# A change to a kernel

A Trainium2 kernel in raw Bass. Each change is traced through the code before it is run; then its result is given, and at the end why.

## The inputs

From the reference program:

~~~python
D_MODEL = 1024
BATCH = 1
SEQ = 512
DEPTH = 1
DEC_BATCH = 8
DEC_SEQ = 16
PAST_LEN = 128
CHUNK = 64
Q_BLOCK = 128
N_MIXERS = 2
SB_HEADS = 16
SB_HEAD_DIM = D_MODEL // SB_HEADS
RW_HEAD_DIM = 64
RW_HEADS = D_MODEL // RW_HEAD_DIM
DECAY_LORA = 64
AAA_LORA = 64
GATE_LORA = 160
N_EXPERTS = 16
N_GROUPS = 4
EXPERTS_PER_GROUP = N_EXPERTS // N_GROUPS
TOP_K = 2
D_EXPERT = 512
NORM_EPS = 1e-6
LNX_EPS = 64e-5
kernel_name = 'hybrid_stickbreak_rwkv7_grouped_moe_stream_step'
_drawn_inputs = setup_inputs
def setup_inputs(seed: int = 0) -> dict:
    key = jax.random.key(seed)
    ks = iter(jax.random.split(key, 48))
    f32 = jnp.float32
    nrm = lambda shape, scale: jax.random.normal(next(ks), shape, f32) * scale
    D = D_MODEL
    return {
        'x_prompt': nrm((BATCH, SEQ, D), 1.0),
        'x_sample': nrm((DEC_BATCH, DEC_SEQ, D), 1.0),
        'cache_sb_k': nrm((DEC_BATCH, PAST_LEN, SB_HEADS, SB_HEAD_DIM), 1.0),
        'cache_sb_v': nrm((DEC_BATCH, PAST_LEN, SB_HEADS, SB_HEAD_DIM), 1.0),
        'state_rw_wkv': nrm((DEC_BATCH, RW_HEADS, RW_HEAD_DIM, RW_HEAD_DIM), 0.5),
        'state_rw_shift': nrm((DEC_BATCH, 1, D), 1.0),
        'c_prompt': nrm((BATCH, D), 1.0),
        'c_sample': nrm((DEC_BATCH, D), 1.0),
        'ada_w': nrm((DEPTH, D, 6 * D), 0.5 * D ** -0.5),
        'ada_b': nrm((DEPTH, 6 * D), 0.02),
        'norm_mix_g': 1.0 + nrm((DEPTH, D), 0.02),
        'norm_ffn_g': 1.0 + nrm((DEPTH, D), 0.02),
        'final_norm_g': 1.0 + nrm((D,), 0.02),
        'sb_w_qkv': nrm((D, 3 * D), D ** -0.5),
        'sb_w_o': nrm((D, D), D ** -0.5),
        'rw_mu': jax.random.uniform(next(ks), (6, D), f32, 0.0, 1.0),
        'rw_w_r': nrm((D, D), D ** -0.5),
        'rw_w_k': nrm((D, D), D ** -0.5),
        'rw_w_v': nrm((D, D), D ** -0.5),
        'rw_w0': jax.random.uniform(next(ks), (D,), f32, -5.0, 0.0),
        'rw_w1': nrm((D, DECAY_LORA), D ** -0.5),
        'rw_w2': nrm((DECAY_LORA, D), 0.5 * DECAY_LORA ** -0.5),
        'rw_a0': nrm((D,), 0.3),
        'rw_a1': nrm((D, AAA_LORA), D ** -0.5),
        'rw_a2': nrm((AAA_LORA, D), 0.5 * AAA_LORA ** -0.5),
        'rw_g1': nrm((D, GATE_LORA), D ** -0.5),
        'rw_g2': nrm((GATE_LORA, D), GATE_LORA ** -0.5),
        'rw_k_k': 0.85 + nrm((D,), 0.02),
        'rw_k_a': 1.0 + nrm((D,), 0.02),
        'rw_r_k': nrm((RW_HEADS, RW_HEAD_DIM), 0.1),
        'rw_lnx_g': 1.0 + nrm((D,), 0.02),
        'rw_lnx_b': nrm((D,), 0.02),
        'rw_w_o': nrm((D, D), D ** -0.5),
        'router_w': nrm((D, N_EXPERTS), D ** -0.5),
        'router_bias': nrm((N_EXPERTS,), 0.01),
        'exp_w_gate': nrm((DEPTH, N_EXPERTS, D, D_EXPERT), D ** -0.5),
        'exp_w_up': nrm((DEPTH, N_EXPERTS, D, D_EXPERT), D ** -0.5),
        'exp_w_down': nrm((DEPTH, N_EXPERTS, D_EXPERT, D), D_EXPERT ** -0.5),
    }
def setup_inputs(seed=0):
    import zlib
    import numpy as np
    out = dict(_drawn_inputs(seed))
    spreads = {}
    factors = {'norm_mix_g': 3.01, 'final_norm_g': 2.883}
    for name, (base, spread) in spreads.items():
        noise = np.random.default_rng([zlib.crc32(name.encode()), seed]).standard_normal(out[name].shape)
        drawn = base * np.exp(spread * noise) if base else spread * noise
        out[name] = __import__('jax').numpy.asarray(drawn.astype(out[name].dtype))
    for name, factor in factors.items():
        out[name] = (out[name] * factor).astype(out[name].dtype)
    return out
~~~

## The kernel

This version passes the check below. Parts that the changes do not touch are left out, as marked.

~~~python
from contextlib import ExitStack
import concourse.bass as bass
from concourse import mybir
F32 = mybir.dt.float32
I32 = mybir.dt.int32
BF16 = mybir.dt.bfloat16
F32R = mybir.dt.float32r
ALU = mybir.AluOpType
ACT = mybir.ActivationFunctionType
AX_X = mybir.AxisListType.X
P = 128
D = 1024
KD = D // P
SEQ = 512
NS = 8
SS = 16
# ... lines 17 to 20 left out
NTP = SEQ // P
# ... lines 22 to 24 left out
NPAIR = H // 2
CW = 32
NG4 = P // CW
ADW = 512
# ... lines 29 to 32 left out
FE = 512
# ... lines 34 to 40 left out
def build(nc, io, ctx):
    def sb(name, shape, dt=F32, c=ctx):
        return c.enter_context(nc.sbuf_tensor(name, shape, dt))
    def next_place():
        return -(-nc.sbuf_base // 32) * 32
    def sem(name):
        return ctx.enter_context(nc.semaphore(name))
# ... lines 48 to 50 left out
    ident = sb("ident", [P, P])
# ... lines 52 to 67 left out
    mod_rows = sb("mod_rows", [P, 8, ADW], c=phase_a)
# ... lines 69 to 96 left out
    ZC = 6 * 512
    ZH = ZC // 2
    ew_at = next_place()
    ew_t = sb("ew_t", [P, ZC], c=phase_a)
    ew_a = sb("ew_a", [P, ZC], c=phase_a)
    ew_w = sb("ew_w", [P, ZC], c=phase_a)
    rows_lo = nc.alloc_sbuf_tensor_at("rows_lo", [P, 6, ADW], F32R, offset=mod_rows_at, align_bytes=32)
    rows_hi = nc.alloc_sbuf_tensor_at("rows_hi", [P, 6, ADW], F32R, offset=ew_at, align_bytes=32)
    ada_w11 = nc.alloc_sbuf_tensor_at("ada_w11", [P, KD, ADW], F32, offset=h_T_at, align_bytes=32)
    ada_w3 = nc.alloc_sbuf_tensor_at("ada_w3", [P, KD, ADW], F32, offset=ew_at + 4 * (ZC + 2 * D), align_bytes=32)
    c_rows = mod_rows[:, 6:8, :].rearrange("p a n -> p (a n)")
    c_tmp = mod_rows[:, 4:6, :].rearrange("p a n -> p (a n)")
    in_rows = v_T[0:64, 0:P]
    xs = [ew_t[:, 0:1024], ew_t[:, 1024:2048], ew_t[:, 2048:3072], ew_a[:, 0:1024], ew_a[:, 1024:2048]]
# ... lines 111 to 176 left out
    UK = KD // RING
# ... lines 178 to 211 left out
    z = ctx.enter_context(nc.psum_tensor("z", [P, ZC], F32))
    fill_ps = ctx.enter_context(nc.psum_tensor("fill_ps", [P, 2, 512], F32))
    turned_pick = z[:, 2048:2048 + NT * P]
    def zb(b, a=0, e=512):
        return z[:, 512 * b + a:512 * b + e]
    def backwards(buf, first, n):
        return bass.AP(tensor=buf, offset=first + n - 1, ap=[[ZC, P], [-1, n]])
    Q_ROWS = (896, 0, 512, 1024)
    PAST_ROWS = 256
    SEGMENTS = ((1024, 512), (512, 384), (896, P), (0, 256), (256, 256))
    K_ROWS = (0, 512, 1024, 896)
    SELF_T, PAST_T = 1280, 1408
    TURNS = tuple((K_ROWS[kb] + P * (qt - kb), Q_ROWS[qt] + P * kb) for kb in range(NTP) for qt in range(kb, NTP)) \
# ... lines 225 to 265 left out
    mod_T_mm = sem("mod_T_mm")
    ada_mm = sem("ada_mm")
    ada_kept = sem("ada_kept")
    z_ready = sem("z_ready")
    fill_ready = sem("fill_ready")
    fill_kept = sem("fill_kept")
    ada11_loaded = sem("ada11_loaded")
    hidden_set = sem("hidden_set")
    left_ready = sem("left_ready")
# ... lines 275 to 280 stand in the diff
    wT_kept = sem("wT_kept")
    o_ready = sem("o_ready")
    o_kept = sem("o_kept")
    rows_loaded = sem("rows_loaded")
    exp_loaded = [sem(f"{c}_loaded") for c in ("gate", "up", "down")]
    x_slot_loaded = sem("x_slot_loaded")
    second_loaded = sem("second_loaded")
    last_down_loaded = sem("last_down_loaded")
    y_slot_stored = sem("y_slot_stored")
# ... lines 290 to 297 left out
    rows_hi_ready = sem("rows_hi_ready")
    rows_lo_ready = sem("rows_lo_ready")
# ... lines 300 to 356 left out
    def phase_b_sync(sp):
        sp.wait_ge(ada_kept, 4 + NPAIR)
        sp.dma_start(mod_rows[BIAS_ROW:BIAS_ROW + 1, :, :].rearrange("p a n -> p (a n)"),
# ... lines 360 to 396 left out
        first = next_of(0)
        sp.wait_ge(lo_ready, RING)
        fetch_over(0, 0, *first)
        sp.wait_ge(lo_ready, 2 * RING)
        fetch_over(1, 0, *first)
# ... lines 402 to 411 left out
        before = next_of(m, -1)
# ... lines 413 to 428 left out
        for i, t in enumerate(TILES):
            sp.wait_ge(y_ready, i + 1)
            dst = yp_v[:, t, :] if t < NTP else ys_v
            sp.dma_start(dst, early_y[:, t, :]).then_inc(y_stored, 16)
        sp.wait_ge(y_stored, 16 * NT)
    def load_expert(sp, i, e, b, cond):
        more = {} if cond is None else {"cond": cond}
        dst = exp_w[:, bass.ds(b, 1), i * 4096:(i + 1) * 4096].rearrange("p b (k f) -> p b k f", f=(FE, FE, D)[i])
        src = io[("exp_w_gate", "exp_w_up", "exp_w_down")[i]][0].rearrange("e (p k) f -> p e k f", p=P)
        sp.dma_start(dst, src[:, bass.ds(e, 1)], **more).then_inc(exp_loaded[i], 16)
    def load_down(sp, e, cond, ks, done):
        dst = exp_w[:, bass.ds(e % 2, 1), 8192 + ks[0] * D:8192 + ks[0] * D + len(ks) * D].rearrange("p b (k f) -> p b k f", f=D)
        src = io["exp_w_down"][0].rearrange("e (p k) f -> p e k f", p=P)
        sp.dma_start(dst, src[:, bass.ds(e, 1), ks[0]:ks[0] + len(ks)], cond=cond).then_inc(done, 16)
# ... lines 443 to 446 left out
    def hi_unit(act, b, u):
        act.activation(w_hi[:, u % RING, :].unsqueeze(1), raw_unit(b, u), ACT.Copy).then_inc(hi_ready, 1)
    def lo_unit(dve, b, u):
        dve.tensor_tensor(w_lo[:, u % RING, :].unsqueeze(1), raw_unit(b, u), w_hi[:, u % RING, :].bitcast(F32).unsqueeze(1),
                          ALU.subtract).then_inc(lo_ready, 1)
# ... lines 452 to 455 left out
    def phase_b_pool(pool):
# ... lines 457 to 490 left out
        for i, first in enumerate((-2.0 * P, -1.0 * P, -2.0 * P - 1.0)):
# ... lines 492 to 509 left out
        for t in range(NT):
            pool.tensor_scalar(last_pick[:, t, :], lane_f[:, :], last_at[:, t:t + 1], last_gate[:, t:t + 1],
                               ALU.is_equal, ALU.mult).then_inc(pick_ready, 1)
# ... lines 513 to 534 left out
    def rms(act, src, dst, done, count):
        act.activation(sq_tmp[:, :], src, ACT.Square, accum_out=dst).then_inc(sq_ready, 1)
        act.wait_ge(sq_ready, count)
        act.activation(dst, dst, ACT.Sqrt, scale=1.0 / D, bias=eps1[:, 0:1]).then_inc(done, 1)
    def phase_b_act(act):
        act.wait_ge(wo_loaded[1], 16)
        for r, dst in ((1, gate1), (3, shift2)):
            act.wait_ge(rows_mm, r + 1)
            act.activation(dst[:, 1, :], pair_ps(r), ACT.Copy).then_inc(rows_kept_act, 1)
        for k in range(NPAIR):
# ... lines 545 to 548 left out
            act.activation(wo_hi[:, k, :], w_o[:, k, D // 2:D], ACT.Copy).then_inc(wo_hi_ready, 1)
        last = NT - 1
# ... lines 551 to 553 left out
        def keep_h2T(u):
            act.wait_ge(h2T_mm, u + 1)
            act.activation(h_T[:, :, u * P:(u + 1) * P], turned_h2(u).rearrange("p (k c) -> p k c", c=P),
                           ACT.Copy).then_inc(h2T_kept, 1)
        def keep_logits(u):
# ... lines 559 to 561 left out
            act.activation(logits_T[:, :], fill_ps[:, 1, 0:P], ACT.Copy).then_inc(route_kept, 1)
        act.wait_ge(proj_added, NT)
        act.activation(sq_tmp[:, 0:D // 2], x_tok[:, last, 0:D // 2], ACT.Square,
                       accum_out=std2[:, last:NT]).then_inc(sq_ready, 1)
# ... lines 566 to 577 left out
        act.activation(sq_tmp[:, D // 2:D], x_tok[:, last, D // 2:D], ACT.Square,
                       accum_out=std2[:, last:NT]).then_inc(sq_ready, 1)
        act.wait_ge(sq_ready, 2 * NT + 1)
        act.activation(std2[:, last:NT], std2[:, last:NT], ACT.Sqrt, scale=1.0 / D, bias=rstd[:, last:NT]).then_inc(std2_ready, 1)
# ... lines 582 to 584 left out
        for i in range(2):
# ... lines 586 to 588 left out
            act.activation(h_T[:, 4 * i:4 * i + 4, last * P:NT * P],
                           turned_h2(last)[:, 512 * i:512 * i + 512].rearrange("p (k c) -> p k c", c=P),
                           ACT.Copy).then_inc(h2T_kept, 1)
        keep_logits(last)
        act.wait_ge(logits_ready, NT)
        act.activation(s_e[:, :, :], fill_ps[:, 0, 0:NT * NE].rearrange("p (t e) -> p t e", e=NE), ACT.Exp,
                       scale=-1.0).then_inc(sig_exp, 1)
        for r in (6, 7):
            act.wait_ge(rows_mm, r + 1)
            act.activation(gate2[:, r - 6, :], pair_ps(r), ACT.Copy).then_inc(rows_kept_act, 1)
# ... lines 599 to 601 left out
        for c in range(2):
            act.wait_ge(first_mm, c + 1)
            act.activation(x_first[:, 512 * c:512 * c + 512], zb(2 + c), ACT.Copy).then_inc(first_kept, 1)
        act.wait_ge(x_slotT_mm, 1)
        act.activation(x_slotT_hi[:, :, :], z[:, 2048:3072].rearrange("p (k c) -> p k c", c=P),
                       ACT.Copy).then_inc(x_hi_ready, 1)
# ... lines 608 to 610 left out
        act.activation(zero_a[:, :], eps1[:, :], ACT.Sigmoid).then_inc(table_set, 1)
        act.wait_ge(table_set, 2)
        act.activation(zero_a[:, :], eps1[:, :], ACT.Copy).then_inc(y_slot_kept, 1)
        act.wait_ge(y_slot_kept, 1)
        def this_up(j):
# ... lines 616 to 629 left out
            act.activation(sig[:, :], zb(0), ACT.Sigmoid).then_inc(gate_sig, 1)
        def last_down(j):
# ... lines 632 to 634 left out
            act.activation(hidT_hi[:, :, :], fill_ps[:, 0, 0:KS * P].rearrange("p (k c) -> p k c", c=P),
                           ACT.Copy).then_inc(hidT_hi_ready, 1)
# ... lines 637 to 639 left out
        def next_x_hi(j):
            act.wait_ge(x_slotT_mm, j + 2)
            act.wait_ge(unit_used, units_before(j) + 2 * RING)
            act.activation(x_slotT_hi[:, :, :], z[:, 2048:3072].rearrange("p (k c) -> p k c", c=P),
                           ACT.Copy).then_inc(x_hi_ready, 1)
# ... lines 645 to 653 left out
        def keep_y(j):
            act.wait_ge(down_ready, j + 1)
            act.wait_ge(y_slot_stored, 16 * (j + 1))
            act.activation(y_slot[:, :], z[:, 1024:2048], ACT.Copy).then_inc(y_slot_kept, 1)
# ... lines 658 to 664 left out
        with act.Fori(1, m + 1) as j:
            act.wait_ge(table_set, j + 1)
            act.activation(zero_a[:, :], eps1[:, :], ACT.Sigmoid).then_inc(table_set, 1)
# ... lines 668 to 673 left out
        act.activation(zero_a[:, :], eps1[:, :], ACT.Sigmoid).then_inc(table_set, 1)
# ... lines 675 to 683 left out
        act.activation(sig[:, :], zb(0), ACT.Sigmoid).then_inc(gate_sig, 1)
        act.wait_ge(pick_turned, 1)
        act.activation(last_pick_T[:, :], turned_pick, ACT.Copy).then_inc(pick_kept, 1)
# ... lines 687 to 690 left out
        for i, c in enumerate((1, 0)):
            if i:
                act.wait_ge(last_y_kept, 1)
            act.activation(y_slot[:, 512 * c:512 * c + 512], zb(2 + c), ACT.Copy).then_inc(last_y_plain, 1)
# ... lines 695 to 697 left out
    def rest_of_wo(dve, c, k):
        cols = slice(c * D // 2, (c + 1) * D // 2)
        dve.wait_ge(wo_hi_ready, c * NPAIR + k + 1)
        dve.tensor_tensor(wo_lo[:, k, cols], w_o[:, k, cols], wo_hi[:, k, :].bitcast(F32),
                          ALU.subtract).then_inc(wo_lo_ready, 1)
    def keep_rows(dve, rs):
        for r in rs:
            kind, part = r // 2, r % 2
            dve.wait_ge(rows_mm, r + 1)
            if kind == 2:
                dve.wait_ge(rows_loaded, 48)
                dve.scalar_tensor_tensor(out=scale2[:, part, :], in0=pair_ps(r), scalar=1.0, in1=g_ffn[:, :],
                                         op0=ALU.add, op1=ALU.mult).then_inc(rows_kept, 1)
            else:
                dst = {0: gate1, 1: shift2}[kind]
                dve.tensor_copy(dst[:, part, :], pair_ps(r)).then_inc(rows_kept, 1)
    def add_projected(dve, q):
        c, t = divmod(q, NT)
        cols = slice(c * D // 2, (c + 1) * D // 2)
# ... lines 717 to 722 left out
        dve.tensor_tensor(tmp[:, cols], proj_ps(q), gate1[:, t // NTP, cols], ALU.mult).then_inc(proj_kept, 1)
        dve.wait_ge(proj_kept, q + 1)
        dve.tensor_tensor(x_tok[:, t, cols], x_tok[:, t, cols], tmp[:, cols], ALU.add).then_inc(proj_added, 1)
    def phase_b_dve(dve):
# ... lines 727 to 737 left out
        def normed(u, halves):
# ... lines 739 to 742 left out
            for cols in [slice(n * i, n * i + n) for i in range(halves)]:
                step(dve.scalar_tensor_tensor(out=h2_tok[:, u, cols], in0=x_tok[:, u, cols], scalar=rstd[:, u:u + 1],
                                              in1=scale2[:, part, cols], op0=ALU.mult, op1=ALU.mult))
                dve.tensor_tensor(h2_tok[:, u, cols], h2_tok[:, u, cols], shift2[:, part, cols], ALU.add).then_inc(h2_ready, 1)
# ... lines 747 to 830 left out
        dve.tensor_tensor(x_slotT_lo[:, :, :], z[:, 2048:3072].rearrange("p (k c) -> p k c", c=P),
                          x_slotT_hi[:, :, :].bitcast(F32), ALU.subtract).then_inc(x_slotT_kept, 1)
# ... lines 833 to 835 left out
        def gate_of(r, src):
            step(dve.tensor_tensor(r_tmp[:, :, :], src[:, :, :], row_f[:, :, r:r + 1].to_broadcast([P, NT, NE]), ALU.is_equal))
            step(dve.tensor_tensor(r_tmp[:, :, :], r_tmp[:, :, :], s_e[:, :, :], ALU.mult))
# ... lines 839 to 842 left out
        step(dve.tensor_tensor(s_e[:, :, :], s_e[:, :, :], tok1[:, :].unsqueeze(2).to_broadcast([P, NT, NE]), ALU.mult))
        gate_of(0, sel)
        def keep_slotT(j):
            rows_T = z[:, 2048:3072].rearrange("p (k c) -> p k c", c=P)
            dve.wait_ge(x_hi_ready, j + 1)
            dve.tensor_tensor(x_slotT_lo[:, :, :], rows_T, x_slotT_hi[:, :, :].bitcast(F32),
                              ALU.subtract).then_inc(x_slotT_kept, 1)
# ... lines 850 to 859 left out
        def keep_split_hidT(j):
            whole = fill_ps[:, 0, :].rearrange("p (k c) -> p k c", c=P)
            dve.wait_ge(hidT_hi_ready, j + 1)
            dve.tensor_copy(hidT[:, KS:KF, :], whole[:, KS:KF, :])
            dve.tensor_tensor(hidT_lo[:, :, :], whole[:, 0:KS, :], hidT_hi[:, :, :].bitcast(F32),
                              ALU.subtract).then_inc(hidT_kept, 1)
        def keep_hidT(j):
            dve.wait_ge(hidT_mm, j + 1)
            dve.tensor_copy(hidT[:, :, :], fill_ps[:, 0, :].rearrange("p (k c) -> p k c", c=P)).then_inc(hidT_kept, 1)
        def gate_by_sig(j):
            dve.wait_ge(gate_sig, j + 1)
            dve.tensor_tensor(sig[:, :], sig[:, :], zb(0), ALU.mult).then_inc(sig_step, 1)
        def keep_hid(j):
            dve.wait_ge(sig_step, j + 1)
            dve.wait_ge(unit_used, units_before(j) + 2 * RING)
            dve.tensor_tensor(hid[:, :], sig[:, :], zb(1), ALU.mult).then_inc(hid_ready, 1)
# ... lines 876 to 900 left out
        def gated_y(buf, t, r, done):
            dve.wait_ge((early_gathered, gathered)[r][t], 16)
            dve.scalar_tensor_tensor(out=buf[:, t, :], in0=buf[:, t, :], scalar=gates12[:, t, r:r + 1],
                                     in1=gate2[:, t // NTP, :], op0=ALU.mult, op1=ALU.mult).then_inc(done, 1)
# ... lines 905 to 913 left out
        def finish(i):
# ... lines 915 to 917 left out
            dve.scalar_tensor_tensor(out=early_y[:, t, :], in0=last_ps(i) if i else x_tok[:, t, :], scalar=rstd[:, t:t + 1],
                                     in1=g_fin, op0=ALU.mult, op1=ALU.mult).then_inc(y_ready, 1)
# ... lines 920 to 936 left out
        for c in range(2):
            if c:
                dve.wait_ge(last_y_plain, 1)
            dve.tensor_tensor(y_last[:, 512 * c:512 * c + 512], zb(2 + c), gate2[:, 0, 512 * c:512 * c + 512],
                              ALU.mult).then_inc(last_y_kept, 1)
# ... lines 942 to 947 left out
        dve.tensor_tensor(late_y[:, NT - 1, :], last_ps(0), gate2[:, 1, :], ALU.mult).then_inc(sample_step, 1)
# ... lines 949 to 962 left out
    def proj_ps(q):
        return fill_ps[:, q, :] if q < 2 else zb(q % 4)
    def project_out(pe, q, ks=range(NPAIR)):
        def acc(lhsT, rhs, start=False, stop=False):
            return pe.matmul(proj_ps(q), lhsT, rhs, start=start, stop=stop, skip_group_check=True)
        c, t = divmod(q, NT)
        if 2 <= q < 4:
            pe.wait_ge(rows_kept_act, 2)
        elif 4 <= q < 6:
            pe.wait_ge(rows_kept, 4)
        elif q >= 6:
            pe.wait_ge(proj_kept, q - 3)
        toks = slice(t * P, (t + 1) * P)
        for k in ks:
            if t == 0:
                pe.wait_ge(wo_lo_ready, c * NPAIR + k + 1)
                if c == 0:
                    pe.wait_ge(o_lo_ready, k + 1)
            acc(o_hi[:, k, toks], wo_hi[:, k, :], start=(k == 0))
            acc(o_hi[:, k, toks], wo_lo[:, k, 512 * c:512 * c + 512])
            mm = acc(o_lo[:, k, toks], wo_hi[:, k, :], stop=(k == NPAIR - 1))
            if q == NT - 1 and k < NPAIR - 1:
                mm.then_inc(wo_used, 1)
        if NPAIR - 1 in ks:
            mm.then_inc(proj_ready, 1)
    def turned_h2(u):
        return z[:, 0:1024] if u == NT - 1 else z[:, 2048:3072]
    def last_ps(i):
        if i == 2:
            return fill_ps[:, :, :].rearrange("p a n -> p (a n)")
        b = (0, 4, None, 2, 0)[i]
        return z[:, 512 * b:512 * b + 1024]
    def phase_b_pe(pe):
        def acc(out, lhsT, rhs, start=False, stop=False):
            return pe.matmul(out, lhsT, rhs, start=start, stop=stop, skip_group_check=True)
        def spread(r):
            kind, part = r // 2, r % 2
            for c in range(2):
                j, out = 2 * kind + c, pair_ps(r)[:, 512 * c:512 * c + 512]
                if kind < 3:
                    pe.wait_ge(rows_lo_ready, j + 1)
                    acc(out, sel_tok_r[:, part, :], rows_hi[:, j, :], start=True)
                    mm = acc(out, sel_tok_r[:, part, :], rows_lo[:, j, :], stop=True)
                else:
                    mm = acc(out, sel_tok_r[:, part, :].bitcast(F32), mod_rows[:, j, :], start=True, stop=True)
            mm.then_inc(rows_mm, 1)
        pe.wait_ge(ada_kept, 4 + NPAIR)
        pe.wait_ge(bias_loaded, 16)
# ... lines 1011 to 1018 stand in the diff
        spread(3)
        project_out(pe, 0, range(NPAIR - 2, NPAIR))
        project_out(pe, 1, range(NPAIR - 2, NPAIR))
        pe.wait_ge(rows_kept_act, 1)
        spread(4)
        pe.wait_ge(rows_kept, 2)
        spread(5)
        def turn_h2(u, ks=range(KD)):
# ... lines 1027 to 1033 left out
            for k in ks:
                mm = pe.transpose(turned_h2(u)[:, k * P:(k + 1) * P], h2_tok[:, u, k * P:(k + 1) * P], ident[:, :])
            mm.then_inc(h2T_mm, 1)
        def route(u):
# ... lines 1038 to 1040 left out
            for k in range(KD):
# ... lines 1042 to 1044 left out
                mm = acc(fill_ps[CW * g:CW * g + CW, 1, 0:P], router_w[:, k, :],
                         h_T[:, k, u * P:(u + 1) * P], start=(k < NG4), stop=(k >= NG4))
            mm.then_inc(route_mm, 1)
        def sum_route(u):
            pe.wait_ge(route_kept, u + 1)
            acc(fill_ps[:, 0, NE * u:NE * (u + 1)], logits_T[:, :], expert_sel[:, :],
                start=(u == 0), stop=True).then_inc(logits_ready, 1)
        for q in range(2, NT + 3):
            project_out(pe, q)
        turn_h2(0)
        project_out(pe, NT + 3)
        turn_h2(1)
        route(0)
        project_out(pe, NT + 4, range(4))
# ... lines 1059 to 1061 left out
        project_out(pe, NT + 4, range(4, NPAIR))
# ... lines 1063 to 1076 left out
        for t in range(NT + 1):
            for u in range(min(t, NT - 1) + 1):
                mm = acc(fill_ps[:, 1, NE * t:NE * (t + 1)], before_b[:, :] if u == t else ones_b[:, :],
                         chosen_b[:, u, :], start=(t == 0), stop=(u == min(t, NT - 1)))
        mm.then_inc(places_mm, 1)
        def turn_slot(src):
            for k in range(KD):
                mm = pe.transpose(z[:, 2048 + k * P:2048 + (k + 1) * P], src[:, :].rearrange("p (c k) -> p k c", k=KD)[:, k, :],
                                  ident[:, :])
            mm.then_inc(x_slotT_mm, 1)
        pe.wait_ge(rows_kept_act, 4)
        for c in range(2):
            for t in range(NT):
                pe.wait_ge(first_ready, t + 1)
                mm = acc(zb(2 + c), first_pick[:, t, :], h2_tok[:, t, 512 * c:512 * c + 512], start=(t == 0), stop=(t == NT - 1))
# ... lines 1092 to 1094 left out
        def half_in(j, i, us=range(RING)):
            for u in us:
                pe.wait_ge(lo_ready, units_before(j) + i * RING + u + 1)
                ks = range(UK * u, UK * (u + 1))
                for k in ks:
                    cols = slice((k - UK * u) * FE, (k - UK * u + 1) * FE)
                    acc(zb(i), x_slotT_hi[:, k, :], w_hi[:, u, cols], start=(k == 0))
                    acc(zb(i), x_slotT_hi[:, k, :], w_lo[:, u, cols])
                if i == 0 and u == 0:
                    pe.wait_ge(x_slotT_kept, j + 1)
                for k in ks:
                    cols = slice((k - UK * u) * FE, (k - UK * u + 1) * FE)
                    mm = acc(zb(i), x_slotT_lo[:, k, :], w_hi[:, u, cols], stop=(k == KD - 1))
                mm.then_inc(unit_used, 1)
        def turn_hid(j):
            pe.wait_ge(hid_ready, j + 2)
            for k in range(KF):
                mm = pe.transpose(fill_ps[:, 0, k * P:(k + 1) * P], hid[:, :].rearrange("p (c k) -> p k c", k=KF)[:, k, :], ident[:, :])
# ... lines 1113 to 1116 left out
        def split_out(j):
# ... lines 1118 to 1121 left out
            for k in range(KS):
                pe.wait_ge(lo_ready, units_before(j) + 2 * RING + k + 1)
                for c in range(2):
                    cols = slice(c * 512, c * 512 + 512)
                    acc(zb(2 + c), hidT_hi[:, k, :], w_hi[:, k, cols], start=(k == 0))
                    acc(zb(2 + c), hidT_hi[:, k, :], w_lo[:, k, cols])
                    mm = acc(zb(2 + c), hidT_lo[:, k, :], w_hi[:, k, cols])
                mm.then_inc(unit_used, 1)
            for k in range(KS, KF):
                for c in range(2):
                    mm = acc(zb(2 + c), hidT[:, k, :],
                             exp_w[:, bass.ds(b, 1), 8192 + k * D + c * 512:8192 + k * D + (c + 1) * 512], stop=(k == KF - 1))
            mm.then_inc(down_ready, 1)
        def out(j):
# ... lines 1136 to 1139 left out
            for c in range(2):
                for k in range(KF):
                    mm = acc(zb(2 + c), hidT[:, k, :],
# ... lines 1143 to 1162 left out
        for t in range(NT):
            pe.wait_ge(pick_ready, t + 1)
            mm = pe.transpose(turned_pick[:, t * P:(t + 1) * P], last_pick[:, t, :], ident[:, :])
# ... lines 1166 to 1176 left out
        def last_rows(i):
# ... lines 1178 to 1180 left out
            for c in (0, 1) if i else (1, 0):
                cols = slice(512 * c, 512 * c + 512)
# ... lines 1183 to 1186 left out
                mm = acc(last_ps(i)[:, cols], last_pick_T[:, t * P:(t + 1) * P], (y_last if i else y_slot)[:, cols],
                         start=True, stop=(i == 0))
            return mm
        def other_rows(i):
# ... lines 1191 to 1195 left out
            for src in (x_tok, late_y) if i < 3 else (x_tok,):
                for c in range(2):
                    cols = slice(512 * c, 512 * c + 512)
                    mm = acc(last_ps(i)[:, cols], ident[:, :], src[:, TILES[i], cols], stop=(src is not x_tok or i >= 3))
# ... lines 1200 to 1216 left out
    def _(sp):
# ... lines 1218 to 1226 left out
        def load_pair(p, first):
            if not first:
# ... lines 1229 to 1231 left out
            if not first:
# ... lines 1233 to 1243 left out
        sp.wait_ge(ada_mm, 1)
# ... lines 1245 to 1247 left out
        def serve_pair(p, more, last_loads=False):
# ... lines 1249 to 1251 left out
            if more:
                load_pair(p + 2, False)
            if last_loads:
                sp.wait_ge(fill_ready, (NPAIR - 1) * FILLS + 4)
                sp.dma_start(w_o[:, :, 0:D // 2], wo_v[:, :, 0:D // 2]).then_inc(wo_loaded[0], 16)
                sp.dma_start(ada_w11[:, :, :], ada_v[:, :, 11 * ADW:12 * ADW]).then_inc(ada11_loaded, 16)
# ... lines 1258 to 1260 left out
            if not last_loads:
                sp.wait_ge(ada_mm, p + 5)
# ... lines 1263 to 1269 left out
    def _(pool):
        pool.memset(ident[:, :], 0.0).then_inc(consts_set, 1)
# ... lines 1272 to 1279 left out
        pool.affine_select(out=ident[:, :], in_=ident[:, :], compare_op=ALU.not_equal, fill=1.0, base=0,
# ... lines 1281 to 1289 left out
            pool.affine_select(out=sel_tok[:, 1, :], in_=sel_tok[:, 1, :], compare_op=ALU.not_equal, fill=1.0,
                               base=-CW * g - 1, pattern=[[-1, NS], [0, SS]],
                               channel_multiplier=1).then_inc(consts_set, 1)
        pool.wait_ge(consts_set, 10 + 3 * NG4)
        pool.affine_select(out=sel_tok[:, :, :], in_=sel_tok[:, :, :], compare_op=ALU.not_equal, fill=1.0,
                           base=-BIAS_ROW, pattern=[[0, 2], [0, P]], channel_multiplier=1).then_inc(consts_set, 1)
        pool.affine_select(out=hidden[:, 3, :], in_=hidden[:, 3, :], compare_op=ALU.is_gt, fill=HIDDEN, base=0,
                           pattern=[[-1, P]], channel_multiplier=1).then_inc(hidden_set, 1)
        pool.wait_ge(hidden_set, 1)
# ... lines 1299 to 1306 stand in the diff
        act.wait_ge(c_loaded, 80)
        act.activation(c_tmp[0:NC, :], c_rows[0:NC, :], ACT.Sigmoid).then_inc(silu_sig, 1)
        act.wait_ge(x_loaded, 32)
        for t in range(NT):
            act.activation(x_sq, x_tok[:, t, :], ACT.Square, accum_out=rstd[:, t:t + 1]).then_inc(sq_ready, 1)
            act.wait_ge(sq_ready, t + 1)
        act.wait_ge(consts_set, 8)
        act.activation(rstd[:, :], rstd[:, :], ACT.Sqrt, scale=1.0 / D, bias=eps1[:, 0:1]).then_inc(std_ready, 1)
        for t in range(NT):
            act.wait_ge(rstd_ready, 1)
            act.activation(xs[t], x_tok[:, t, :], ACT.Copy, scale=rstd[:, t:t + 1]).then_inc(xs_ready, 1)
        def split_w(p, cs=range(3)):
            for c in cs:
                act.wait_ge(wqkv_loaded[c], 16 * (p + 1))
                act.activation(wp_hi[:, c], w_pair[:, c], ACT.Copy).then_inc(wp_hi_ready, 1)
        act.wait_ge(ada_mm, 3)
        split_w(0, [0])
        for k in range(KD):
            act.wait_ge(hT_ready, k + 1)
            act.activation(h_hi[:, k, 0:SEQ], h_T[:, k, 0:SEQ], ACT.Copy).then_inc(h_hi_ready, 1)
        split_w(0, [1, 2])
        act.wait_ge(hT_ready, KD + 2 * KD)
        act.activation(h_hi[:, :, SEQ:TOK], h_T[:, :, SEQ:TOK], ACT.Copy).then_inc(h_hi_ready, 1)
        split_w(1)
        act.preload_act_table(ACT.Sigmoid)
        def attend(p, split, last=False):
            heads = (slice(0, ZH), slice(ZH, ZC))
            def round_o(ks):
                for k in ks:
                    act.activation(o_hi[:, k, :], o_T[:, k, :], ACT.Copy).then_inc(o_hi_ready, 1)
            def round_wo(ks):
                for k in ks:
                    act.activation(wo_hi[:, k, :], w_o[:, k, 0:D // 2], ACT.Copy).then_inc(wo_hi_ready, 1)
# ... lines 1340 to 1358 stand in the diff
                round_wo((NPAIR - 2, NPAIR - 1))
                act.wait_ge(bias_loaded, 16)
                for j in range(6):
                    act.activation(rows_hi[:, j, :], mod_rows[:, j, :], ACT.Copy).then_inc(rows_hi_ready, 1)
            act.wait_ge(o_ready, p + 1)
            act.activation(o_T[:, bass.ds(p, 1), 0:SEQ], zb(0).unsqueeze(1), ACT.Copy)
            act.activation(o_T[:, bass.ds(p, 1), SEQ:TOK], zb(1, 0, P).unsqueeze(1), ACT.Copy).then_inc(o_kept, 1)
            if split:
                split_w(p + 2)
            if last:
                for k in (NPAIR - 2, NPAIR - 1):
                    act.wait_ge(o_kept, k + 2)
                    act.activation(o_hi[:, k, :], o_T[:, k, :], ACT.Copy).then_inc(o_hi_ready, 1)
# ... lines 1372 to 1374 left out
        attend(NPAIR - 1, False, last=True)
        phase_b_act(act)
    @block.vector
    def _(dve):
        dve.wait_ge(silu_sig, 1)
        dve.tensor_tensor(c_rows[0:NC, :], c_rows[0:NC, :], c_tmp[0:NC, :], ALU.mult).then_inc(silu_ready, 1)
        dve.wait_ge(setup_T, 1)
        dve.wait_ge(consts_set, 8)
        dve.tensor_copy(c_T[:, :, 0:NC], fill_ps[:, 0, 0:KD * NC].rearrange("p (k c) -> p k c", c=NC)).then_inc(setup_T_used, 1)
        dve.tensor_copy(ada_bT[:, :], fill_ps[:, 0, 128:128 + 6 * KD]).then_inc(setup_T_used, 1)
        dve.tensor_copy(norm_gT[:, :], fill_ps[:, 0, 128 + 6 * KD:128 + 8 * KD]).then_inc(setup_T_used, 1)
        dve.wait_ge(consts_set, 10)
        dve.tensor_copy(ident_b[:, :], ident[:, :]).then_inc(ident_b_ready, 1)
        dve.wait_ge(std_ready, 1)
        dve.reciprocal(rstd[:, :], rstd[:, :]).then_inc(rstd_ready, 1)
        for j in range(4):
            dve.wait_ge(ada_mm, j + 1)
            dve.tensor_copy(mod_rows[:, j, :], fill_ps[:, 1, :]).then_inc(ada_kept, 1)
        dve.wait_ge(mod_T_mm, 1)
        dve.tensor_tensor(mod_T[:, :, :], fill_ps[:, 0, 0:2 * KD * NC].rearrange("p (k c) -> p k c", c=NC),
                          ada_bT[:, 0:2 * KD].unsqueeze(2).to_broadcast([P, 2 * KD, NC]), ALU.add).then_inc(small_dve, 1)
        dve.wait_ge(small_dve, 1)
        dve.scalar_tensor_tensor(out=scale_T[:, :, :], in0=mod_T[:, KD:2 * KD, :], scalar=1.0,
                                 in1=norm_gT[:, 0:KD].unsqueeze(2).to_broadcast([P, KD, NC]),
                                 op0=ALU.add, op1=ALU.mult).then_inc(modT_ready, 1)
        dve.wait_ge(modT_ready, 1)
        def split_w(p, cs=range(3)):
            for c in cs:
                dve.wait_ge(wp_hi_ready, 3 * p + c + 1)
                dve.tensor_tensor(wp_lo[:, c], w_pair[:, c], wp_hi[:, c].bitcast(F32), ALU.subtract).then_inc(wp_lo_ready, 1)
        for k in range(KD + 1):
            if k < KD:
                dve.wait_ge(xsT_ready, k + 1)
                dve.tensor_scalar(h_T[:, k, 0:SEQ], zb(k % 6), scale_T[:, k, 0:1], mod_T[:, k, 0:1],
                                  ALU.mult, ALU.add).then_inc(hT_ready, 1)
            if k == 1:
                split_w(0, [0])
            if k >= 1:
                dve.wait_ge(h_hi_ready, k)
                dve.tensor_tensor(h_lo[:, k - 1, 0:SEQ], h_T[:, k - 1, 0:SEQ], h_hi[:, k - 1, 0:SEQ].bitcast(F32),
                                  ALU.subtract).then_inc(h_lo_ready, 1)
        split_w(0, [1, 2])
        def keep(p, f):
            dve.wait_ge(fill_ready, p * FILLS + fill_place(f) + 1)
            src = zb(4) if f == 8 else fill_ps[:, f % 2, :]
            blocks = src.rearrange("p (s k) -> p s k", k=P)
            if f == 0:
                ins = dve.tensor_scalar(q_T[:, 0:SEQ], src, SCALE, None, ALU.mult)
            elif f == 1:
                ins = dve.tensor_copy(k_T[:, 0:SEQ], src)
            elif f == 2:
                ins = dve.tensor_copy(v_T[:, :], src)
# ... lines 1427 to 1436 left out
            elif f == 8:
                dve.tensor_scalar(q_T[:, SEQ:TOK], src[:, 0:P], SCALE, None, ALU.mult)
                for e in range(2):
                    cols = src[:, 0:P].rearrange("p (g e i) -> p g e i", e=2, i=SS)[:, :, e, :]
                    dst = q_eo[:, e, :].rearrange("p (g e i) -> p g e i", e=2, i=SS)[:, :, e, :]
                    dve.tensor_scalar(dst, cols, SCALE, None, ALU.mult)
                ins = dve.tensor_copy(k_T[:, SEQ:TOK], src[:, P:2 * P])
            ins.then_inc(fill_kept, 1)
        keep(0, 0)
        for a in range(2):
            ks = slice(4 * a, 4 * a + 4)
            hs = h_T[:, ks, SEQ:TOK]
            dve.wait_ge(xsT_ready, KD + 1 + a)
            for k in range(4 * a, 4 * a + 4):
                hv = h_T[:, k, SEQ:TOK].rearrange("p (s q) -> p s q", q=SS)
                src = zb(2 + a, 128 * (k % 4), 128 * (k % 4) + 128).rearrange("p (s q) -> p s q", q=SS)
                dve.tensor_tensor(hv, src, scale_T[:, k, 1:NC].unsqueeze(2).to_broadcast([P, NS, SS]),
                                  ALU.mult).then_inc(hT_ready, 1)
# ... lines 1455 to 1458 left out
                              ALU.add).then_inc(hT_ready, 1)
        dve.wait_ge(h_hi_ready, KD + 1)
        dve.tensor_tensor(h_lo[:, :, SEQ:TOK], h_T[:, :, SEQ:TOK], h_hi[:, :, SEQ:TOK].bitcast(F32),
                          ALU.subtract).then_inc(h_lo_ready, 1)
        def keep_slice(p, src):
            dve.wait_ge(ada_mm, p + 5)
            dve.tensor_copy(mod_rows[:, bass.ds(p, 1), :], src.unsqueeze(1)).then_inc(ada_kept, 1)
        def rest_of_o(k):
            dve.wait_ge(o_hi_ready, k + 1)
# ... lines 1468 to 1475 stand in the diff
                ins.then_inc(scanned, 1)
            def weigh(h):
# ... lines 1478 to 1492 stand in the diff
            if more:
                for f in (2, 3, 4, 5, 8):
                    keep(p + 1, f)
                dve.wait_ge(kv_stored, 64 * (p + 1))
                dve.wait_ge(o_ready, p + 1)
                for f in (6, 7):
# ... lines 1499 to 1513 stand in the diff
            keep(0, f)
        dve.tensor_copy(zero_f[:, :], eps1[:, :]).then_inc(o_kept, 1)
        split_w(1)
        dve.wait_ge(consts_set, 11 + 3 * NG4)
        dve.tensor_copy(sel_tok_r[:, :, :], sel_tok[:, :, :]).then_inc(sel_ready, 1)
        with dve.Fori(0, NPAIR - 2) as p:
            attend(p, True, True)
        attend(NPAIR - 2, True, False)
        attend(NPAIR - 1, False, False)
        phase_b_dve(dve)
    @block.tensor
    def _(pe):
        def ada_slice(src, out):
            for k in range(KD):
                g = k % NG4
                mm = pe.matmul(out[CW * g:CW * g + CW, :], c_T[:, k, :], src[:, k, :],
                               start=(k < NG4), stop=(k >= NG4), skip_group_check=True)
            return mm
        def transposes(srcs, out):
            for i, s in enumerate(srcs):
                mm = pe.transpose(out[:, i * P:(i + 1) * P], s, ident[:, :])
# ... lines 1535 to 1538 left out
        for k in range(KD):
            pe.transpose(fill_ps[:, 0, k * NC:(k + 1) * NC], c_rows[0:NC, k * P:(k + 1) * P], ident[0:NC, 0:NC])
        pe.transpose(fill_ps[:, 0, 128:128 + 64], in_rows, ident[0:64, 0:64]).then_inc(setup_T, 1)
        def slice_by_channel(j):
            pe.wait_ge(ada_kept, j + 1)
            for k in range(4 * j, 4 * j + 4):
                mm = pe.matmul(fill_ps[:, 0, k * NC:(k + 1) * NC], mod_rows[:, j, (k % 4) * P:(k % 4 + 1) * P],
# ... lines 1546 to 1548 left out
        for j in range(4):
            pe.wait_ge(ada_loaded[j], 16)
            if j >= 1:
                pe.wait_ge(ada_kept, j)
            ada_slice(ada_w[:, j] if j < 3 else ada_w3, fill_ps[:, 1, :]).then_inc(ada_mm, 1)
            if j >= 1:
                slice_by_channel(j - 1)
            if j in (1, 2):
                pe.wait_ge(xs_ready, NT)
                for k in range(3 * j - 3, 3 * j):
                    transposes([xs[t][:, k * P:(k + 1) * P] for t in range(NTP)], zb(k)).then_inc(xsT_ready, 1)
        slice_by_channel(3).then_inc(mod_T_mm, 1)
        for k in (6, 7):
            pe.wait_ge(hT_ready, k - 5)
            transposes([xs[t][:, k * P:(k + 1) * P] for t in range(NTP)], zb(k % 6)).then_inc(xsT_ready, 1)
        def project(p, f, first=False):
            out = fill_ps[:, f % 2, :]
            if f == 0 and not first:
                pe.wait_ge(fill_kept, p * FILLS - 1)
            elif f == 1 and not first:
                pe.wait_ge(fill_kept, p * FILLS)
            elif f == 8:
                out = zb(4)
                if not first:
# ... lines 1573 to 1576 left out
            if f < 3:
                pe.wait_ge(wp_lo_ready, 3 * p + f + 1)
                for k in range(KD):
                    if first and f == 0:
# ... lines 1581 to 1585 left out
            elif f == 3:
                if first:
# ... lines 1588 to 1596 left out
            elif f < 8:
                src = (k_T, v_T)[f - 6]
                mm = transposes([src[:, t * P:(t + 1) * P] for t in range(NTP)], out)
# ... lines 1600 to 1606 left out
        def scores(p):
            pe.wait_ge(fill_kept, p * FILLS + 7)
            pe.wait_ge(o_kept, p + 1)
            def score(h, at, queries, keys, start=False):
                d = slice(HD * h, HD * h + HD)
                at += h * ZH
                return acc(z[:, at:at + keys.stop - keys.start], q_T[d, queries], k_T[d, keys], start=start)
            for h in range(2):
                score(h, Q_ROWS[3], slice(3 * P, SEQ), slice(0, SEQ), True)
            for h in range(2):
                score(h, Q_ROWS[2], slice(2 * P, 3 * P), slice(0, 3 * P), True)
            for h in range(2):
                score(h, Q_ROWS[0], slice(0, P), slice(0, P))
            pe.wait_ge(ada_kept, p + 4)
            for h in range(2):
                score(h, Q_ROWS[1], slice(P, 2 * P), slice(0, 2 * P), True)
            for h in range(2):
                score(h, PAST_ROWS + P, slice(SEQ, TOK), slice(SEQ, TOK))
            for e in range(2):
                for g in range(NG4):
                    for h in range(2):
                        d, at, own = slice(HD * h, HD * h + HD), h * ZH + PAST_ROWS, slice(CW * g, CW * g + CW)
                        acc(z[own, at:at + P], q_eo[d, e, own], past_kT[d, 2 * g + e, :])
            pe.wait_ge(ident_b_ready, 1)
            pe.wait_ge(hidden_set, 2)
            for h in range(2):
                for at, lo, hi in ((Q_ROWS[3] + 3 * P, 0, 1), (Q_ROWS[2] + 2 * P, 0, 2), (Q_ROWS[1] + P, 1, 4)):
                    at += h * ZH
# ... lines 1635 to 1645 stand in the diff
            pe.wait_ge(past_v_loaded, 16 * (p + 1))
            for kb in range(NTP):
                for h in range(2):
                    src = h * ZH + K_ROWS[kb]
                    n = SEQ - kb * P
                    acc(z[HD * h:HD * h + HD, kb * P:SEQ], v_tok[:, kb, HD * h:HD * h + HD],
                        ew_w[:, src:src + n], start=(kb == 0))
            for h in range(2):
                acc(z[HD * h:HD * h + HD, 512:640], v_tok[:, NTP, HD * h:HD * h + HD],
                    ew_w[:, h * ZH + SELF_T:h * ZH + SELF_T + P], start=True)
            for s in range(NS):
                for h in range(2):
                    c = h * ZH + PAST_T + SS * s
                    mm = acc(z[HD * h:HD * h + HD, 512 + SS * s:512 + SS * (s + 1)],
                             past_v[:, s, HD * h:HD * h + HD], ew_w[:, c:c + SS])
            mm.then_inc(o_ready, 1)
        def modulate(p):
            pe.wait_ge(ada_loaded[0], 16 * (p + 2))
            ada_slice(ada_w[:, 0], zb(3)).then_inc(ada_mm, 1)
        def attend(p, more):
            scores(p)
            if more:
                for f in range(3):
                    project(p + 1, f)
                turn_w(p, 0)
                turn_w(p, 1)
                for f in (3, 4, 5, 8):
                    project(p + 1, f)
                values(p)
                for f in (6, 7):
                    project(p + 1, f)
                modulate(p)
# ... lines 1678 to 1688 stand in the diff
            pe.wait_ge(hT_ready, 3 + a)
            transposes([xs[NTP][:, k * P:(k + 1) * P] for k in range(4 * a, 4 * a + 4)],
                       zb(2 + a)).then_inc(xsT_ready, 1)
        for f in (1, 2, 3, 4, 5, *LATE_FILLS):
            project(0, f, first=True)
        with pe.Fori(0, NPAIR - 2) as p:
            attend(p, True)
        attend(NPAIR - 2, True)
        attend(NPAIR - 1, False)
# ... lines 1698 to 1703 left out
def kernel(**inputs):
# ... lines 1705 to 1709 left out
    for name in _INS:
        a = _np.ascontiguousarray(inputs[name])
        arrays[f"in_{name}"] = a
        io[name] = nc.dram_tensor(f"in_{name}", a.shape, mybir.dt.from_np(a.dtype), kind="ExternalInput").ap()
    for name, shape in _OUTS.items():
        io[name] = nc.dram_tensor(f"out_{name}", shape, F32, kind="ExternalOutput").ap()
# ... lines 1716 to 1719 left out
~~~

## The check

Each version is built for the chip and then run in the instruction-level simulator with its race detector on. The run must end, and the outputs must be finite and agree with the reference within bounds. A version can fail by a data race, a semaphore race, a deadlock, NaN or inf, wrong values, a read of memory that it has not written, or a refusal by the build. The simulator fills memory that was never written with NaN and refuses most reads of bytes that still belong to an earlier tile.

## Change 1, to the kernel above

~~~diff
--- before.py
+++ after.py
@@ -275,6 +275,9 @@
     take_ready = sem("take_ready")
     scanned = sem("scanned")
     ident_b_ready = sem("ident_b_ready")
+    left_begun = sem("left_begun")
+    w_begun = sem("w_begun")
+    wT_rest_kept = sem("wT_rest_kept")
     sel_ready = sem("sel_ready")
     w_ready = sem("w_ready")
     wT_mm = sem("wT_mm")
@@ -1011,8 +1014,8 @@
         pe.wait_ge(sel_ready, 1)
         spread(0)
         spread(1)
-        project_out(pe, 0, range(4, NPAIR - 2))
-        project_out(pe, 1, range(NPAIR - 2))
+        project_out(pe, 0, range(3, NPAIR - 2))
+        project_out(pe, 1, range(2, NPAIR - 2))
         pe.wait_ge(o_kept, 1 + NPAIR)
         spread(2)
         pe.wait_ge(rows_kept, 1)
@@ -1299,8 +1302,6 @@
         own = hidden[:, 3, :].rearrange("p (s j) -> p s j", s=NS)
         pool.affine_select(out=own, in_=own, compare_op=ALU.is_ge, fill=HIDDEN, base=SS - 1,
                            pattern=[[SS, NS], [0, SS]], channel_multiplier=-1).then_inc(hidden_set, 1)
-        for k in range(NPAIR):
-            rest_of_wo(pool, 0, k)
         phase_b_pool(pool)
     @block.scalar
     def _(act):
@@ -1340,19 +1341,26 @@
             if last:
                 act.wait_ge(fill_ready, NPAIR * FILLS)
                 act.wait_ge(o_kept, NPAIR - 1)
-                round_o(range(2))
+                round_o(range(4))
                 act.wait_ge(wo_loaded[0], 16)
                 act.wait_ge(ada_mm, 3 + NPAIR)
                 round_wo(range(2))
             act.wait_ge(z_ready, p + 1)
-            for a in heads:
-                act.activation(ew_a[:, a], z[:, a], ACT.Sigmoid, scale=-1.0).then_inc(left_ready, 1)
-            for a in heads:
+            for h, a in enumerate(heads):
+                if last and h == 0:
+                    act.activation(ew_a[:, 1024:ZH], z[:, 1024:ZH], ACT.Sigmoid, scale=-1.0).then_inc(left_begun, 1)
+                    act.activation(ew_a[:, 0:1024], z[:, 0:1024], ACT.Sigmoid, scale=-1.0).then_inc(left_ready, 1)
+                else:
+                    act.activation(ew_a[:, a], z[:, a], ACT.Sigmoid, scale=-1.0).then_inc(left_ready, 1)
                 act.activation(ew_t[:, a], z[:, a], ACT.Sigmoid).then_inc(take_ready, 1)
             if last:
-                round_o(range(2, NPAIR - 2))
-                round_wo(range(2, NPAIR - 2))
+                act.wait_ge(ada_mm, 4 + NPAIR)
+                act.activation(mod_rows[:, NPAIR - 1, :], zb(0), ACT.Copy).then_inc(ada_kept, 1)
+                round_o(range(4, NPAIR - 2))
             for h, a in enumerate(heads):
+                if last and h == 1:
+                    round_wo(range(2, NPAIR - 2))
+                    a = slice(ZH, ZH + ZH // 2)
                 act.wait_ge(wT_mm, 2 * p + h + 1)
                 act.activation(ew_w[:, a], z[:, a], ACT.Copy).then_inc(wT_kept, 1)
             if last:
@@ -1468,8 +1476,13 @@
             dve.tensor_tensor(o_lo[:, k, :], o_T[:, k, :], o_hi[:, k, :].bitcast(F32), ALU.subtract).then_inc(o_lo_ready, 1)
         def attend(p, more, split):
             def scan(h):
-                dve.wait_ge(left_ready, 2 * p + h + 1)
-                for first, n in SEGMENTS:
+                if h == 0 and not more:
+                    dve.wait_ge(left_begun, 1)
+                else:
+                    dve.wait_ge(left_ready, 2 * p + h + 1)
+                for i, (first, n) in enumerate(SEGMENTS):
+                    if i == 1 and h == 0 and not more:
+                        dve.wait_ge(left_ready, 2 * p + h + 1)
                     first += h * ZH
                     ins = dve.tensor_tensor_scan(backwards(ew_a, first, n), backwards(ew_a, first, n), zeros[:, 0:n], 1.0,
                                                  ALU.mult, ALU.add)
@@ -1478,15 +1491,21 @@
                 a, b = h * ZH, h * ZH + ZH - 1
                 dve.wait_ge(take_ready, 2 * p + h + 1)
                 dve.wait_ge(scanned, 2 * p + h + 1)
+                if h == 1 and not more:
+                    mid = ZH + 1024
+                    dve.tensor_tensor(ew_t[:, mid:b], ew_t[:, mid:b], ew_a[:, mid + 1:b + 1], ALU.mult).then_inc(w_begun, 1)
+                    b = mid
                 dve.tensor_tensor(ew_t[:, a:b], ew_t[:, a:b], ew_a[:, a + 1:b + 1], ALU.mult).then_inc(w_ready, 1)
             if not more:
+                for k in range(4):
+                    rest_of_o(k)
                 for k in range(2):
-                    rest_of_o(k)
+                    rest_of_wo(dve, 0, k)
             scan(0)
-            scan(1)
+            weigh(0)
             if more:
                 keep(p + 1, 0)
-            weigh(0)
+            scan(1)
             if more:
                 keep(p + 1, 1)
             weigh(1)
@@ -1499,15 +1518,26 @@
                     keep(p + 1, f)
                 keep_slice(p, zb(3))
             else:
-                keep_slice(p, fill_ps[:, 1, :])
-                for k in range(2, NPAIR - 2):
+                def rest_of_rows(js):
+                    for j in js:
+                        dve.wait_ge(rows_hi_ready, j + 1)
+                        dve.tensor_tensor(rows_lo[:, j, :], mod_rows[:, j, :], rows_hi[:, j, :].bitcast(F32),
+                                          ALU.subtract).then_inc(rows_lo_ready, 1)
+                rest_of_wo(dve, 0, 2)
+                dve.wait_ge(wT_mm, 2 * p + 2)
+                cols = slice(ZH + ZH // 2, ZC)
+                dve.tensor_copy(ew_w[:, cols], z[:, cols]).then_inc(wT_rest_kept, 1)
+                rest_of_wo(dve, 0, 3)
+                for k in (4, 5):
                     rest_of_o(k)
-                for j in range(6):
-                    dve.wait_ge(rows_hi_ready, j + 1)
-                    dve.tensor_tensor(rows_lo[:, j, :], mod_rows[:, j, :], rows_hi[:, j, :].bitcast(F32),
-                                      ALU.subtract).then_inc(rows_lo_ready, 1)
+                rest_of_rows(range(2))
+                for k in range(4, NPAIR - 2):
+                    rest_of_wo(dve, 0, k)
+                rest_of_rows(range(2, 4))
                 for k in (NPAIR - 2, NPAIR - 1):
                     rest_of_o(k)
+                    rest_of_wo(dve, 0, k)
+                rest_of_rows(range(4, 6))
             if split:
                 split_w(p + 2)
         for f in (1, 2, 3, 4, 5, *LATE_FILLS):
@@ -1635,11 +1665,13 @@
                     mm = acc(z[:, at:at + P * (hi - lo)], ident_b[:, :],
                              hidden[:, lo:hi, :].rearrange("p a n -> p (a n)"), stop=True)
             mm.then_inc(z_ready, 1)
+        def turn_blocks(h, turns):
+            for dst, src in turns:
+                mm = pe.transpose(z[:, h * ZH + dst:h * ZH + dst + P], ew_t[:, h * ZH + src:h * ZH + src + P], ident[:, :])
+            return mm
         def turn_w(p, h):
             pe.wait_ge(w_ready, 2 * p + h + 1)
-            for dst, src in TURNS:
-                mm = pe.transpose(z[:, h * ZH + dst:h * ZH + dst + P], ew_t[:, h * ZH + src:h * ZH + src + P], ident[:, :])
-            mm.then_inc(wT_mm, 1)
+            turn_blocks(h, TURNS).then_inc(wT_mm, 1)
         def values(p):
             pe.wait_ge(wT_kept, 2 * p + 2)
             pe.wait_ge(fill_kept, (p + 1) * FILLS)
@@ -1678,11 +1710,20 @@
                 return
             pe.wait_ge(fill_kept, NPAIR * FILLS)
             project_out(pe, 0, range(2))
+            project_out(pe, 1, range(2))
+            pe.wait_ge(take_ready, 2 * p + 1)
             pe.wait_ge(ada11_loaded, 16)
-            ada_slice(ada_w11, fill_ps[:, 1, :]).then_inc(ada_mm, 1)
-            turn_w(p, 0)
-            turn_w(p, 1)
-            project_out(pe, 0, range(2, 4))
+            ada_slice(ada_w11, zb(0)).then_inc(ada_mm, 1)
+            pe.wait_ge(w_ready, 2 * p + 1)
+            turn_blocks(0, [t for t in TURNS if t[0] >= 512])
+            pe.wait_ge(ada_kept, 4 + NPAIR)
+            turn_blocks(0, [t for t in TURNS if t[0] < 512]).then_inc(wT_mm, 1)
+            pe.wait_ge(w_begun, 1)
+            turn_blocks(1, [t for t in TURNS if t[1] >= 1024])
+            pe.wait_ge(w_ready, 2 * p + 2)
+            turn_blocks(1, [t for t in TURNS if t[1] < 1024]).then_inc(wT_mm, 1)
+            project_out(pe, 0, range(2, 3))
+            pe.wait_ge(wT_rest_kept, 1)
             values(p)
         project(0, 0, first=True)
         for a in range(2):
~~~

### Trace

1. Hunks in order.
- H1: new semaphores `left_begun`, `w_begun`, `wT_rest_kept`.
- H2: `phase_b_pe` projects q=0 from k=3 and q=1 from k=2 (`fill_ps[:, 0]`, `fill_ps[:, 1]`).
- H3: Pool's `rest_of_wo(pool, 0, k)` loop is removed (`wo_lo`, `wo_hi_ready`, `wo_lo_ready`).
- H4: ACT `attend`: `round_o(range(4))`; sigmoids interleaved per head; last pair splits head 0 (`left_begun`); new copy `zb(0)` to `mod_rows[:, 7]` (`ada_kept`); `round_wo(2..5)` moved; head 1 `ew_w` copy cut to 1536:2304.
- H5: DVE `scan` takes split waits on the last pair.
- H6: DVE `weigh(1)` split (`w_begun`); order scan0, weigh0, keep, scan1; `rest_of_wo` on DVE.
- H7: DVE last pair: `keep_slice` gone, copy `z[:, 2304:3072]` to `ew_w` (`wT_rest_kept`), reordered rests.
- H8: `turn_blocks` factored out.
- H9: PE last pair: q=1 projection, `ada_slice` into `zb(0)`, transposes in four groups.

2. Constants: `KD` = 8; D = 1024 with 64-wide heads gives H = 16, `NPAIR` = 8, last p = 7. `ZC` = 3072, `ZH` = 1536. Head 0 owns banks 0-2 of `z`, head 1 banks 3-5. `ZH + ZH // 2` = 1536 + 768 = 2304. Bank 4 covers columns 2048:2560, so 2304 lies in the middle of it.

3. The two evacuations of head 1 on the last pair. ACT, h = 1: `act.wait_ge(wT_mm, 2 * p + h + 1)` is 16, then `act.activation(ew_w[:, a], z[:, a], ACT.Copy)` with a = 1536:2304, banks 3 and 4. DVE: `dve.wait_ge(wT_mm, 2 * p + 2)` is 16, then `dve.tensor_copy(ew_w[:, cols], z[:, cols])` with cols 2304:3072, banks 4 and 5. Both read all 128 partitions, hence all four quadrants of bank 4.

4. Does any wait order these two reads? On DVE, the preceding instruction `rest_of_wo(dve, 0, 2)` waits `wo_hi_ready` ≥ 3. ACT raises that to 3 in `round_wo(range(2, 6))` at k = 2, which stands before ACT's head 1 copy. So it does not place DVE after the copy. The next DVE wait, `wo_hi_ready` ≥ 4, comes after the `tensor_copy`. DVE never waits on `wT_kept`. On ACT, no wait on `wT_rest_kept` is printed; only PE waits on it. Both engines are released by the same increment of `wT_mm`.

5. The Trainium skill, "PSUM — Partial Sum Buffer", states that two engines on one bank × quadrant at once raise `PSUM_COLLISION`, a ScalarE read against a VectorE read included, even at disjoint columns, and that guards go by bank, not by address. The ACT and DVE reads of bank 4 are such an unordered pair. The old code had ACT alone reading 1536:3072, so the conflict is new.

6. Earlier places, in run order. Pairs 0-6: ACT now issues left0, take0, left1, take1. `left_ready` and `take_ready` still gain 2 per pair, h = 0 first. DVE p = 0: scan0 waits `left_ready` 1, weigh0 waits `take_ready` 1 and `scanned` 1, scan1 waits `left_ready` 2. p = 3: 7, 7, 8. weigh0 reads `ew_a[:, 1:1536]`, writes `ew_t[:, 0:1535]`; ACT meanwhile writes only 1536 upward. Disjoint.

7. Can `turn_w(p, 0)` now overwrite banks 0-2 while ACT reads them? `w_ready` 2p+1 follows `take_ready` 2p+1, the last ACT read of head 0. ACT is then on banks 3-5. For head 1, `w_ready` 2p+2 follows take1. PE `project(p + 1, 2)` needs an earlier `keep`; its wait for f = 2 is left out. `keep(p + 1, 0)` comes after weigh0 and `keep(p + 1, 1)` after scan1, neither behind `wT_mm`, so the printed lines form no cycle.

8. Last pair, scan0: segment (1024, 512) needs `ew_a[:, 1024:1536]`, covered by `left_begun` 1. Segments from i = 1 lie in 0:1024 and wait `left_ready` 15, raised by the second activation. Covered.

9. `ada_slice(ada_w11, zb(0))` overwrites bank 0. It waits `take_ready` 15, after both head 0 sigmoids. `ada_mm`: 4 from setup, 7 from `modulate` (p = 0..6), this one makes 12 = `4 + NPAIR`. ACT waits 12 and copies bank 0. `start=(k < NG4)` opens each quadrant, so all 128 partitions are written. `ada_kept` likewise: 4 + 7 + 1 = 12. Is the ACT increment ordered behind DVE's eleventh? `scores(7)` waits `ada_kept` ≥ 11 before `z_ready` 8, which ACT waits on. One meaning for 12.

10. PE transposes, head 0: dst ≥ 512 avoids bank 0; dst < 512 waits `ada_kept` 12. The tail of `TURNS` is left out; each block is 128 wide and the printed dst values are multiples of 128, so none straddles 512. Does `ada_kept` 12 depend on PE beyond this point? ACT's copy needs only `ada_mm` 12. No cycle.

11. Head 1: `w_begun` covers `ew_t[:, 2560:3071]`; blocks with src ≥ 1024 read from 2560. The first multiply reads `ew_a[:, 2561:3072]`; the second writes `ew_t[:, 1536:2560]`, reading up to `ew_a[:, 2560]`. Together they cover the old range. PE writes banks 3-5 after take1, since weigh1 waits `take_ready` 16 first.

12. `wo_lo_ready` now comes from DVE alone, k = 0,1 | 2 | 3 | 4,5 | 6,7: in order, total 8, each behind `wo_hi_ready` k+1. The removed Pool loop carried only those `wo_hi_ready` waits; the body of `phase_b_pool` is mostly left out. `o_lo_ready`: 0..3 | 4,5 | 6,7, matched by ACT `round_o(4)`, `round_o(4..5)`, and the tail. `project_out(pe, 0, range(2))` needs both counts at 2, supplied by DVE before scan0. ACT's `ada_mm` ≥ 11 wait is met by `modulate(6)`.

13. q = 1 has t = 1 and no waits in `project_out`; it follows q = 0 for the same k, whose waits covered `wo_lo` and `o_lo` k. It writes `fill_ps[:, 1]` after `fill_kept` ≥ `NPAIR * FILLS`. k coverage: q0 = 0,1 | 2 | 3..5 | 6,7; q1 = 0,1 | 2..5 | 6,7, `start` only at k = 0. Does another group clear bank `fill_ps[:, 1]` in between? `ada_slice` moved to `zb(0)`; `pair_ps` is left out. `project_out(pe, 0, range(2, 3))` waits `wo_lo_ready` 3, made by DVE before its `wT_mm` wait; ACT makes `wo_hi_ready` 3 after `wT_mm` 15. No cycle.

14. `values(7)` waits `wT_kept` 16 and, before it, `wT_rest_kept` 1, so all of `ew_w` is written. `rows_hi` aliases `ew_t` (3072 columns); ACT writes it after `wT_mm` 16, when PE has finished reading `ew_t`. `rest_of_rows` keeps its `rows_hi_ready` waits in order 1..6.

15. Weighing. The counts balance, no cycle appears, and every SBUF read has its writer. One fault remains: the ACT read of `z[:, 1536:2304]` and the DVE read of `z[:, 2304:3072]` share bank 4 with no ordering on any schedule, both released by `wT_mm` 16. It is a read against a read at disjoint columns, which leaves some room for the detector to let it through. The forecast is a PSUM bank conflict in the last pair, reported as a data race.

Verdict before the run: it fails with a data race (chance of passing: 22 in 100).

### Result

The version failed with a data race.

~~~text
PsumBankConflict: PSUM bank conflict (core 0): Activation READ(z) and the earlier DVE READ(z) both use PSUM bank 4, partitions 0-31, and nothing orders them: the earlier instruction is DVE instruction #295 and engine Activation is only synchronized with DVE instructions through #293.
Prior Instruction I-1877 : DVE TensorCopy wait:S[wT_mm]>=16 out=[dt.float32@ew_w_set+2304:[[3072, 128], [1, 768]]] in=[dt.float32@z_set+2304:[[3072, 128], [1, 768]]]  update:S[wT_rest_kept]++1
Current Instruction I-980 : ACT Activation wait:S[wT_mm]>=16 out=[dt.float32@ew_w_set+1536:[[3072, 128], [1, 768]]] in=[dt.float32@z_set+1536:[[3072, 128], [1, 768]], 0, 1, 0] func=ActivationFunctionType.Copy  update:S[wT_kept]++1
~~~

## Trying a fix

Steps 3 to 5 found it: the message's I-980, Activation from z+1536, and I-1877, DVE instruction #295 from z+2304, meet in bank 4. Both waits are `wT_mm` 16; Activation knows DVE only through #293. The cut must fall on a bank edge: 2560 gives DVE bank 5 alone.

~~~diff
--- before.py
+++ after.py
@@ -1361,5 +1361,5 @@
                 if last and h == 1:
                     round_wo(range(2, NPAIR - 2))
-                    a = slice(ZH, ZH + ZH // 2)
+                    a = slice(ZH, ZH + 1024)
                 act.wait_ge(wT_mm, 2 * p + h + 1)
                 act.activation(ew_w[:, a], z[:, a], ACT.Copy).then_inc(wT_kept, 1)
@@ -1526,5 +1526,5 @@
                 rest_of_wo(dve, 0, 2)
                 dve.wait_ge(wT_mm, 2 * p + 2)
-                cols = slice(ZH + ZH // 2, ZC)
+                cols = slice(ZH + 1024, ZC)
                 dve.tensor_copy(ew_w[:, cols], z[:, cols]).then_inc(wT_rest_kept, 1)
                 rest_of_wo(dve, 0, 3)
~~~

ACT now reads 1536:2560, banks 3 and 4, and DVE reads 2560:3072, bank 5, so the two copies need no order. Together they still fill head 1 of `ew_w`, and `values` waits for both. No count changes. The remaining risk is a hidden fault after this point, chiefly in the mostly left-out `phase_b_pool`, which lost the Pool loop's waits; the printed waits otherwise hold together. Chance of passing: 80 in 100.

The patched version passed the check.

The run confirms that moving the cut to 2560 removes the conflict; the patched version was not run on a chip. It cures the fault and adds no wait, giving up only the even split: ACT copies 1024 columns, DVE 512. "The cut must fall on a bank edge" is too strong, since a wait between the two reads would also order them. The two hunks were tested together. The forecast's doubt about `phase_b_pool` rested on left-out lines.

## Why change 1 failed

The deciding rule comes from the Trainium skill, "PSUM — Partial Sum Buffer": two engines may not touch one bank × quadrant at once, read against read and disjoint columns included. Before the change ACT alone copied 1536:3072, so no second reader stood beside it.

On a chip the harm comes when the two reads are in bank 4 at the same time: the page reports `PSUM_COLLISION`, status 1004 and mostly wrong data for colliding readers (not run for this kernel).

The trace in hindsight. Steps 3 to 5 decided it, and they hold. The doubt in step 15, "some room for the detector to let it through", is settled: the detector reports read against read at disjoint columns.

These rest on left-out lines: step 7 (the wait for f = 2), step 10 (the tail of `TURNS`), step 12 (`phase_b_pool`) and step 13 (`pair_ps`). The patched version keeps those places unchanged and passes, which clears them in the simulator only. The trace named no second fault, and the run showed none.

To carry over. When the evacuation of a PSUM range is split between ScalarE and VectorE and nothing orders the two reads, divide the cut column, counted from a bank start, by 512 fp32: if it is not on a bank boundary and the partitions share a quadrant, move the cut to a bank boundary or put a wait between the reads. The same holds for any two accesses, reads or writes, by two different engines among TensorE, ScalarE and VectorE that share a bank and a quadrant.
